# A change to a kernel

A Trainium2 kernel in Tile. Each change is traced through the code before it is run; then its result is given, and at the end why.

## The inputs

From the reference program:

~~~python
D_MODEL = 2048
BATCH = 1
SEQ = 256
DEPTH = 2
S5_WIDTH = D_MODEL
S5_GROUP = 16
S5_GROUPS = S5_WIDTH // S5_GROUP
S5_STATE = 64
S5_DT_MIN = 1e-3
S5_DT_MAX = 1e-1
ATT_HEADS = 16
ATT_HEAD_DIM = D_MODEL // ATT_HEADS
Q_LORA = 512
KV_LORA = 512
IDX_HEADS = 16
IDX_DIM = 128
IDX_TOPK = 256
Q_BLOCK = 128
DSA_IN_WIDTH = Q_LORA + KV_LORA + IDX_DIM + IDX_HEADS
REL_BUCKETS = 32
REL_MAX_DIST = 128
MOE_GROUPS = 4
MOE_PER_GROUP = 8
MOE_EXPERTS = MOE_GROUPS * MOE_PER_GROUP
MOE_TOPK = 2
MOE_FF = 256
DN_ALPHA = (2 * DEPTH) ** 0.25
DN_BETA = (8 * DEPTH) ** -0.25
N_S5_LAYERS = (DEPTH + 1) // 2
N_DSA_LAYERS = DEPTH // 2
LN_EPS = 1e-5
RMS_EPS = 1e-6
kernel_name = "hybrid_s5_dsa_hmoe_deepnorm"
~~~

The reference program's inputs, by name, type and shape:

~~~text
x: float32 [1, 256, 2048]
rel_bias: float32 [32, 16]
s5_w_in: float32 [1, 2048, 2048]
s5_a_re: float32 [1, 128, 64]
s5_a_im: float32 [1, 128, 64]
s5_log_dt: float32 [1, 128]
s5_b_re: float32 [1, 128, 64, 16]
s5_b_im: float32 [1, 128, 64, 16]
s5_c_re: float32 [1, 128, 16, 64]
s5_c_im: float32 [1, 128, 16, 64]
s5_d: float32 [1, 128, 16]
s5_w_glu: float32 [1, 2048, 2048]
s5_w_out: float32 [1, 2048, 2048]
dsa_w_in: float32 [1, 2048, 1168]
dsa_q_norm: float32 [1, 512]
dsa_kv_norm: float32 [1, 512]
dsa_w_uq: float32 [1, 512, 2048]
dsa_w_qidx: float32 [1, 512, 2048]
dsa_w_uk: float32 [1, 16, 128, 512]
dsa_w_uv: float32 [1, 16, 512, 128]
dsa_w_out: float32 [1, 2048, 2048]
moe_w_group: float32 [2, 2048, 4]
moe_b_group: float32 [2, 4]
moe_w_expert: float32 [2, 2048, 32]
moe_b_expert: float32 [2, 32]
moe_w_gate: float32 [2, 32, 2048, 256]
moe_w_up: float32 [2, 32, 2048, 256]
moe_w_down: float32 [2, 32, 256, 2048]
ln_mix_g: float32 [2, 2048]
ln_mix_b: float32 [2, 2048]
ln_ffn_g: float32 [2, 2048]
ln_ffn_b: float32 [2, 2048]
~~~

## The kernel

This version passes the check below. Parts that the changes do not touch are left out, as marked.

~~~python
import itertools
import math
from contextlib import ExitStack
import concourse.bass as bass
import concourse.tile as tile
from concourse import mybir
from concourse.bass import ds
from concourse._compat import with_exitstack
F32 = mybir.dt.float32
F32R = mybir.dt.float32r
BF16 = mybir.dt.bfloat16
I32 = mybir.dt.int32
AF = mybir.ActivationFunctionType
OP = mybir.AluOpType
AX = mybir.AxisListType
D = 2048
L = 256
P = 128
KC = D // P
CB = 512
NBLK = D // CB
GP = 16
NST = 64
NPAIR = 64
ALPHA = 4.0 ** 0.25
MAGIC = 1.5 * 2.0 ** 23
# ... lines 27 to 32 stand in the diff
TOPK = 64
NEXP = 32
CAP = 32
WCAP = 64
NQ = NEXP // 4
FF = 256
# ... lines 39 to 43 left out
def dram(ap, offset, dims):
    return bass.AP(tensor=ap.tensor, offset=ap.offset + offset, ap=dims)
@with_exitstack
def kernel_body(ctx: ExitStack, tc: tile.TileContext, A, out):
    nc = tc.nc
    V, S, G, T = nc.vector, nc.scalar, nc.gpsimd, nc.tensor
    const = ctx.enter_context(tc.tile_pool(name="const", bufs=1))
    ringp = ctx.enter_context(tc.tile_pool(name="ring", bufs=RING))
    accp = ctx.enter_context(tc.tile_pool(name="accp", bufs=1, reuse_waits="tile"))
    def mm(o, l, r, start, stop):
        T.matmul(o, l, r, start=start, stop=stop)
    def keep_warm(p, n):
        for _ in range(n):
            mm(p[:, 0:P], ident, ident, True, True)
# ... lines 58 to 61 left out
    def parts(src, dst):
        S.activation(dst[0], src, AF.Copy)
        V.tensor_tensor(dst[1], src, dst[0].bitcast(F32), op=OP.subtract)
# ... lines 65 to 72 left out
    def new_acc():
        accs.append(accp.tile([P, 2, D], F32, name="acc", tag="acc"))
    plan = []
    issued = []
    spare, spare_pool, last_spare = set(), [None], {}
    def issue():
        i = len(issued)
        if i < len(plan):
            t = (spare_pool[0] if i in spare else ringp).tile([P, 4096], F32, name="ring", tag="ring")
            plan[i](t)
            issued.append(t)
    taken = [0]
    def take():
        t = issued[taken[0]]
        taken[0] += 1
        return t
    def col_block(w, cols, rows_p, rows_c):
        def f(t):
            nc.sync.dma_start(t.rearrange("p (c n) -> p c n", c=KC),
                              dram(w, cols, [[rows_p, P], [rows_c, KC], [1, CB // 2]]))
        return f
    between = []
    def w_in_first(t):
        for k in range(2):
            nc.sync.dma_start(t.rearrange("p (c n) -> p c n", c=KC)[:, 8 * k:8 * k + 8],
                              dram(A["s5_w_in"], k * 8 * D, [[KC * D, P], [D, 8], [1, CB // 2]]))
            while between:
                between.pop(0)()
    def w_in_blk(b):
        return col_block(A["s5_w_in"], b * 256, KC * D, D)
    def w_glu_blk(b):
        return col_block(A["s5_w_glu"], b * 256, D, P * D)
    def out_blk(w, b, h):
        def f(t):
            nc.sync.dma_start(t.rearrange("p (c n) -> p c n", c=8),
                              dram(w, h * 8 * P * D + b * CB, [[D, P], [P * D, 8], [1, CB]]))
        return f
    def gb(g, b, i):
        def f(t):
            nc.sync.dma_start(t[:, 0:D], dram(A[g], i * D, [[0, P], [1, D]]))
            nc.sync.dma_start(t[:, D:2 * D], dram(A[b], i * D, [[0, P], [1, D]]))
        return f
# ... lines 115 to 125 stand in the diff
                plan.append(out_blk(A["s5_w_out"], b, h))
        plan.append(gb("ln_mix_g", "ln_mix_b", 0))
    accs = []
    class _Acc:
        def __getitem__(self, k):
            return accs[-1][k]
    acc = _Acc()
    ident = const.tile([P, P], F32, name="ident")
    def iota_diff(t):
        G.iota(t, pattern=[[1, P]], base=0, channel_multiplier=-1, allow_small_or_imprecise_dtypes=True)
    iota_diff(ident)
    V.tensor_scalar(ident, ident, 0.0, None, op0=OP.is_equal)
    def bucket_runs():
# ... lines 139 to 143 left out
        arr = [int(b[max(255 - i, 0)]) for i in range(384)]
        runs, st = [], 0
        for i in range(1, 385):
            if i == 384 or arr[i] != arr[st]:
                runs.append((st, i, arr[st]))
                st = i
        return runs
    lnp = ctx.enter_context(tc.tile_pool(name="lnp", bufs=1))
    drp = ctx.enter_context(tc.tile_pool(name="dad", bufs=1, space=bass.MemoryType.DRAM))
    scr = drp.tile([HEADS, P, 384], F32, name="scr")
    def bias_rows(relT, arr):
# ... lines 155 to 166 stand in the diff
            for c2 in range(2):
                for h in range(2):
                    T.transpose(p[:, c2 * 256 + h * 128:c2 * 256 + (h + 1) * 128], src[:, h, c + c2::KC], ident)
            S.activation(xT[:, c - c0:c - c0 + 2, :], p.rearrange("p (a b) -> p a b", a=2), AF.Copy)
    def s5():
        with ExitStack() as ph:
            big = ph.enter_context(tc.tile_pool(name="s5big", bufs=2, reuse_waits="tile"))
            late = ExitStack()
            prm = late.enter_context(tc.tile_pool(name="s5p", bufs=1, reuse_waits="tile"))
            prep, pbs = ExitStack(), ExitStack()
            keep = pbs.enter_context(tc.tile_pool(name="s5k", bufs=1, side="right", reuse_waits="tile"))
            ppb = pbs.enter_context(tc.tile_pool(name="s5pb", bufs=1, side="right", space=bass.MemoryType.PSUM, reuse_waits="tile"))
            tmp = prep.enter_context(tc.tile_pool(name="s5t", bufs=1, side="right", reuse_waits="tile"))
            pu = ph.enter_context(tc.tile_pool(name="s5u", bufs=1, space=bass.MemoryType.PSUM, reuse_waits="tile"))
            pro = prep.enter_context(tc.tile_pool(name="s5pro", bufs=3, space=bass.MemoryType.PSUM, reuse_waits="tile"))
            def small(name, shape):
                return tmp.tile(shape, F32, name=name)
            are = small("are", [64, 128]); aim = small("aim", [64, 128]); ldt = small("ldt", [64, 2])
            x = big.tile([P, 2, D], F32, name="x", tag="big")
            nc.sync.dma_start(ldt, dram(A["s5_log_dt"], 0, [[2, 64], [1, 2]]))
# ... lines 187 to 193 stand in the diff
                    nc.sync.dma_start(braw[i], dram(A[n], 0, [[P * GP, 64], [GP, P], [1, GP]]))
            between.append(load_b)
            issue()
            tbp = late.enter_context(tc.tile_pool(name="s5tb", bufs=2, reuse_waits="tile"))
            crp = late.enter_context(tc.tile_pool(name="s5c", bufs=3, reuse_waits="tile"))
            cr = {}
            def st_cr(cb, eng):
                cr[cb] = [crp.tile([P, NST], F32, name=f"cr{i}") for i in range(2)]
                for i, n in enumerate(("s5_c_re", "s5_c_im")):
                    eng.dma_start(cr[cb][i], dram(A[n], cb * P * NST, [[NST, P], [1, NST]]))
            for cb in range(3):
# ... lines 205 to 218 stand in the diff
                k = small(name + "k", [64, n]); f = small(name + "f", [64, n]); q = small(name + "q", [64, n])
                e = keep.tile([64, n], F32, name=name + "e"); s = small(name + "s", [64, n])
                si = tmp.tile([64, n], I32, name=name + "si")
                xc = small(name + "x", [64, n])
                fill = list(fill)
                def nxt():
# ... lines 225 to 230 left out
                V.tensor_scalar(k, k, MAGIC, None, op0=OP.subtract)
# ... lines 232 to 248 left out
                    nxt()
                return e, s
            v64 = lambda t: t.rearrange("p (a b) -> p a b", a=2)
            xr = small("xr", [64, 128]); th = small("th", [64, 128])
            phi = small("phi", [64, 128])
            t1 = small("t1", [64, 128]); t2 = small("t2", [64, 128]); fr = small("fr", [64, 128])
# ... lines 255 to 267 stand in the diff
                    S.activation(tb[cb][1][:, j, :], iot, AF.Identity, scale=PHI[:, pr:pr + 1], bias=cmag)
            def st_f(cb):
                V.scalar_tensor_tensor(fl(tb[cb][0]), fl(tb[cb][1]), MAGIC, fl(tb[cb][0]), op0=OP.subtract, op1=OP.subtract)
            keep_warm(pro.tile([P, 512], F32, name="mm"), W_S5[0])
            dt, _ = expm1_exp("dt", ldt, 2, [])
            V.tensor_scalar(are, are, -1e-4, None, op0=OP.min)
            dtb = dt[:, :, None].to_broadcast([64, 2, 64])
            V.tensor_tensor(v64(xr), v64(are), dtb, op=OP.mult)
            V.tensor_tensor(v64(th), v64(aim), dtb, op=OP.mult)
            def angle():
                V.tensor_tensor(fr, phi, t1, op=OP.subtract)
                S.activation(sn, fr, AF.Sin, scale=TWO_PI)
                S.activation(sh, fr, AF.Sin, scale=PI_LO)
            def to_phi():
# ... lines 282 to 288 stand in the diff
            pus = {}
            def st_u(cb, c0=0, c1=KC):
# ... lines 291 to 299 stand in the diff
                    mm(p[:, 0:L], w[:, c, (cb % 2) * 128:(cb % 2 + 1) * 128], xT[:, c, :], c == 0, c == KC - 1)
                if c1 < KC:
# ... lines 302 to 308 stand in the diff
                transpose_x(x, xT, pro, (2 * k,))
                if 2 <= k < 6:
                    st_u(0, 2 * (k - 2), 2 * (k - 1))
            r, em1 = expm1_exp("r", xr, 128, [
                lambda: V.tensor_scalar(phi, th, 1.0 / (2.0 * math.pi), None, op0=OP.mult),
                lambda: V.tensor_scalar(t1, phi, MAGIC, MAGIC, op0=OP.add, op1=OP.subtract),
                lambda: x_tr(0), lambda: x_tr(1), angle, to_phi, lambda: x_tr(2),
                lambda: V.tensor_tensor(den, are, are, op=OP.mult),
                lambda: V.tensor_tensor(t1, aim, aim, op=OP.mult),
                lambda: V.tensor_tensor(den, den, t1, op=OP.add),
                lambda: V.scalar_tensor_tensor(s2, sh, -2.0, sh, op0=OP.mult, op1=OP.mult)])
            zT = big.tile([P, KC, L], F32, name="zT", tag="big")
            pb = [ppb.tile([P, GP, 64], F32, name=f"pb{i}", bufs=1) for i in range(2)]
            def st_pb(i, g):
                for k in range(8 * g, 8 * g + 8):
                    T.transpose(pb[i][:, k, :], braw[i][:, :, k], ident[0:64, 0:64])
# ... lines 325 to 331 left out
            V.tensor_tensor(ni, r, sn, op=OP.mult)
            V.reciprocal(den, den)
            V.scalar_tensor_tensor(nr, s2, 1.0, em1, op0=OP.add, op1=OP.mult)
            V.tensor_tensor(t1, ni, aim, op=OP.mult)
            V.tensor_tensor(nr, nr, s2, op=OP.add)
            V.tensor_tensor(ki, ni, are, op=OP.mult)
            V.tensor_tensor(kr, nr, are, op=OP.mult)
            V.tensor_tensor(t2, nr, aim, op=OP.mult)
            V.tensor_tensor(kr, kr, t1, op=OP.add)
            V.tensor_tensor(ki, ki, t2, op=OP.subtract)
            V.tensor_tensor(kr, kr, den, op=OP.mult)
# ... lines 343 to 442 stand in the diff
                V.scalar_tensor_tensor(y, uT[cb], DD[:, cb:cb + 1], yp[:, 0:L], op0=OP.mult, op1=OP.add)
                S.activation(y2, y, AF.Square, scale=math.sqrt(0.044715))
            def st_g2(cb):
                y, y2, yp = yy[cb]
                V.scalar_tensor_tensor(y2, y2, 1.0, y, op0=OP.add, op1=OP.mult)
                S.activation(y2, y2, AF.Tanh, scale=SQ2PI)
            def st_g3(cb):
# ... lines 450 to 455 stand in the diff
                             start=(cb == 0 and ob % 2 == 0), stop=cb == KC - 1, skip_group_check=True)
            gx = []
            def st_x(c0, c1):
                if c0 == 0:
                    gx.extend((pu.tile([P, 2, L], F32, name="u"), take().rearrange("p (c n) -> p c n", c=KC)))
                for c in range(c0, c1):
# ... lines 462 to 524 stand in the diff
            st_glu(cb - 1, range(NG))
            st_y(cb); st_g1(cb); st_g2(cb); st_g3(cb)
            st_x(14, 15)
            st_glu(cb, range(NG))
            st_x(15, 16)
            for _ in range(NG // 2 + 1):
                issue()
            sT = [big.tile([P, KC, L], F32R, name="sTr", tag="big")]
            tgs = []
# ... lines 534 to 541 stand in the diff
                S.activation(tg, src, AF.Tanh, scale=0.25)
                V.scalar_tensor_tensor(tg, tg, 1.0, zT[:, ob, :], op0=OP.add, op1=OP.mult)
                tgs.append((ob, tg))
            late.close()
            wk = ph.enter_context(tc.tile_pool(name="s5w2", bufs=1, reuse_waits="tile"))
            spl = ph.enter_context(tc.tile_pool(name="s5sp", bufs=3, reuse_waits="tile"))
# ... lines 548 to 555 stand in the diff
                ws[i] = split(spl, ws["w"][:, (i % 8) * 512:(i % 8 + 1) * 512])
                if i % 8 == 7:
                    issue()
            w_split(0)
            todo = [lambda ob=ob: st_sig(ob, gl[ob // 2][:, ob % 2, :]) for ob in range(NG)]
            todo += [lambda ob=ob: st_sig(NG + ob, gx[0][:, ob, :]) for ob in range(2)]
            for c in range(0, KC, 4):
                parts(fl(zT[:, c:c + 4]), [fl(t[:, c:c + 4]) for t in (zr, zl)])
                if c == 0:
# ... lines 565 to 571 stand in the diff
                    for i, (a, b) in enumerate(((0, 0), (0, 1), (1, 0))):
                        for c2 in range(2):
                            for k in range(2):
                                n = c2 * 256 + k * 128
                                T.matmul(pg[:, k, :], ws[8 * o + c // 2][a][:, n:n + 128], (zr, zl)[b][:, c + c2, :],
                                         start=c + c2 + k + i == 0, stop=c + c2 == KC - 1 and i == 2, skip_group_check=True)
# ... lines 578 to 586 stand in the diff
            return out_proj(lambda c, h: [t[:, c, h * 128:(h + 1) * 128] for t in sT], po, spl, todo)()
    def out_proj(parts_of, pmm, spl, todo=()):
        stt = lnp.tile([P, 2, NBLK, 6], F32, name="ln_st")
        w, ws, po, rest, at = {}, {}, {}, list(todo), [0]
        N = 16 * NBLK
        def w_split(i):
            if i >= N:
                return
            if i % 8 == 0:
                w[0] = take().rearrange("p (c n) -> p c n", c=8)
# ... lines 597 to 599 left out
        def evac(b, h):
            bs = slice(b * CB, (b + 1) * CB)
            p = po[b][h]
            rest.append(lambda: V.scalar_tensor_tensor(acc[:, h, bs], acc[:, h, bs], ALPHA, p, op0=OP.mult, op1=OP.add))
            rest.append(lambda: V.bn_stats(stt[:, h, b, :], acc[:, h, bs]))
# ... lines 605 to 614 left out
                    po[b] = [pmm[b % 2].tile([P, 512], F32, name="mm") for _ in range(2)]
# ... lines 616 to 647 left out
    def ln_start(stt):
        if isinstance(stt, tuple):
            stt, gbt = stt
        else:
            gbt = take()
# ... lines 653 to 657 left out
        return mv, ve, gbt[:, 0:D], gbt[:, D:2 * D]
    def layer_norm(stt):
        mv, ve, g, b = ln_start(stt)
        cut = lambda t, q: t.rearrange("p (k c) -> p k c", c=KC)[:, :, 4 * q:4 * q + 4]
        def centre(q, h):
            V.scalar_tensor_tensor(cut(acc[:, h], q), cut(acc[:, h], q), mv[:, h, 0:1], cut(g, q), op0=OP.subtract, op1=OP.mult)
        rs = newton_rsqrt(ve, 2, [lambda q=q, h=h: centre(q, h) for q in range(2) for h in range(2)])
        def shift(q, h):
            V.scalar_tensor_tensor(cut(acc[:, h], q), cut(acc[:, h], q), rs[:, h:h + 1], cut(b, q), op0=OP.mult, op1=OP.add)
        return centre, shift, rs
    def last_norm(stt):
        with ExitStack() as ph:
            one = ph.enter_context(tc.tile_pool(name="fin", bufs=1, reuse_waits="tile"))
            ps = ph.enter_context(tc.tile_pool(name="finp", bufs=1, space=bass.MemoryType.PSUM, reuse_waits="tile"))
# ... lines 672 to 683 left out
            N = CB
            cs = [slice(c, c + N) for c in range(0, D, N)]
            row = ident[0:1, 0:1].to_broadcast([1, P])
            po = []
            for k, s in enumerate(cs):
                po.append(ps.tile([P, N], F32, name=f"po{k}"))
                mm(po[k], row, b[0:1, s], True, False)
            keep_warm(ps.tile([P, N], F32, name="junk"), W_END)
            def centre(h, s):
                V.scalar_tensor_tensor(acc[:, h, s], acc[:, h, s], mv[:, h, 0:1], g[:, s], op0=OP.subtract, op1=OP.mult)
            def store(h, s):
                nc.sync.dma_start(dram(out, h * P * D + s.start, [[D, P], [1, N]]), acc[:, h, s])
# ... lines 696 to 699 left out
            V.tensor_scalar(dg, ident, y[:, 1:2], None, op0=OP.mult)
            def shift(k):
                s = cs[k]
                V.scalar_tensor_tensor(acc[:, 0, s], acc[:, 0, s], y[:, 0:1], b[:, s], op0=OP.mult, op1=OP.add)
# ... lines 704 to 706 left out
            for k, s in enumerate(cs):
                if k > 1:
                    centre(1, s)
                mm(po[k], dg, acc[:, 1, s], False, True)
                S.activation(acc[:, 1, s], po[k], AF.Copy)
# ... lines 712 to 715 left out
    def gu_part(n, li, e, half):
        def f(t):
            for i in range(2):
                nc.sync.dma_start(t[:, i * D:(i + 1) * D],
                                  dram(A[n], (li * NEXP + e + i) * D * FF + half * 8 * FF, [[KC * FF, P], [1, 8 * FF]]))
        return f
    def dn_cols(li, e, half):
        def f(t):
            for j in range(2):
                nc.sync.dma_start(t[:, j * D:(j + 1) * D].rearrange("p (j n) -> p j n", j=2),
                                  dram(A["moe_w_down"], (li * NEXP + e + j) * FF * D + half * 1024,
                                       [[2 * D, P], [D, 2], [1, 1024]]))
        return f
    def dn_all(li, e):
        def f(t):
            nc.sync.dma_start(t, dram(A["moe_w_down"], (li * NEXP + e) * FF * D, [[2 * D, P], [1, 2 * D]]))
        return f
    def plan_moe(li):
        todo = []
        for qd in range(NQ):
            if qd == NQ - 1:
                at_gb = len(todo)
                todo.append(lambda t: None)
            for half in range(2):
                for n in ("moe_w_gate", "moe_w_up"):
                    for i in range(2):
                        todo.append(gu_part(n, li, 4 * qd + 2 * i, half))
            if qd < NQ - 1:
                for e in range(4):
                    todo.append(dn_all(li, 4 * qd + e))
            else:
                for half in range(2):
                    for i in range(2):
                        todo.append(dn_cols(li, 4 * qd + 2 * i, half))
        i = RING - 1
        while i < len(todo):
            spare.add(len(plan) + i)
            last_spare[li] = len(plan) + i
            i += RING + (i + RING < at_gb)
        plan.extend(todo)
    def moe(li, stt):
        with ExitStack() as ph:
            pool = lambda st, n, b, **k: st.enter_context(tc.tile_pool(name=n, bufs=b, reuse_waits="tile", **k))
            PS = dict(space=bass.MemoryType.PSUM)
# ... lines 760 to 763 left out
            prp = pool(pre, "mopre", 1, side="right")
# ... lines 765 to 773 left out
            G.dma_start(wge, dram(A["moe_w_group"], li * D * 4, [[KC * 4, P], [4, KC], [1, 4]]))
            G.dma_start(wex, dram(A["moe_w_expert"], li * D * NEXP, [[KC * NEXP, P], [NEXP, KC], [1, NEXP]]))
            bT = prp.tile([P, KC], F32, name="bT")
            G.dma_start(bT, dram(A["ln_mix_b"], li * D, [[KC, P], [1, KC]]))
            rbias = prp.tile([P, 36], F32, name="rbias")
            G.dma_start(rbias[:, 0:32], dram(A["moe_b_expert"], li * 32, [[0, P], [1, 32]]))
            G.dma_start(rbias[:, 32:36], dram(A["moe_b_group"], li * 4, [[0, P], [1, 4]]))
            S.activation(wr[:, :, 0:32], wex, AF.Copy)
            S.activation(wr[:, :, 32:36], wge, AF.Copy)
# ... lines 783 to 785 left out
            G.tensor_tensor(bw, wr, bT[:, :, None].to_broadcast([P, KC, 36]), op=OP.mult)
            gbr = sm("gbr", [8, 2, 256], F32R); gbl = sm("gbl", [8, 2, 256], F32R)
            id8 = sm("id8", [8, 8], F32R)
            for i, n in enumerate(("ln_ffn_g", "ln_ffn_b")):
                G.dma_start(gb8[:, i], dram(A[n], li * D, [[256, 8], [1, 256]]))
            slot1 = sm("slot1", [P, WCAP])
            G.iota(slot1, pattern=[[1, WCAP]], base=1, channel_multiplier=0, allow_small_or_imprecise_dtypes=True)
            slotp = sm("slotp", [P, 1])
            for j in range(4):
                G.iota(slotp[CAP * j:CAP * j + CAP], pattern=[[1, 1]], base=1, channel_multiplier=1,
                       allow_small_or_imprecise_dtypes=True)
            identb = sm("identb", [P, P], BF16)
            G.tensor_copy(identb, ident)
            trib = sm("trib", [P, P], BF16)
            G.memset(trib, 1.0)
            G.affine_select(trib, trib, pattern=[[1, P]], compare_op=OP.is_gt, fill=0.0, base=0, channel_multiplier=-1)
            oneb = sm("oneb", [P, P], BF16)
            G.memset(oneb, 1.0)
            gl = sm("gl", [P, 2, 16]); el = sm("el", [P, 2, 40])
            rp = sm("rp", [P, 2, 2, 8]); gr8 = sm("gr8", [P, 2, 8])
            for t in (gl, el, rp, gr8):
                G.memset(t, PAD)
            G.tensor_copy(id8, ident[0:8, 0:8])
            G.tensor_copy(gbr, gb8)
            G.tensor_tensor(gbl, gb8, gbr.bitcast(F32), op=OP.subtract)
            sbw = prp.tile([P, 36], F32, name="sbw")
            xT += [prp.tile([P, 4, L], F32, name=f"xT{i}") for i in range(1, 4)]
            xr = one.tile([P, 2, D], F32R, name="xr")
            xl = one.tile([P, 2, D], F32R, name="xl")
            pl = plg.tile([P, 2, 256], F32, name="pl")
            pjk = pool(pre, "mjk", 2, side="right", **PS)
# ... lines 817 to 825 left out
            keep_warm(pmm.tile([P, 512], F32, name="mm"), 8)
            centre, shift, rs = layer_norm(stt)
# ... lines 828 to 877 left out
            p = pmm.tile([P, 512], F32, name="mm")
# ... lines 879 to 887 left out
            pt = pl.rearrange("p a b -> p (a b)")
# ... lines 889 to 920 left out
            wk = pool(ph, "mow", 2)
# ... lines 922 to 930 left out
            def xs_tile():
                return wk.tile([P, KC, P], F32, name="xs")
            def gather(ohr, q, xs):
                p = pmm.tile([P, 512], F32, name="mm")
# ... lines 935 to 943 left out
                p = pmm.tile([P, 512], F32, name="mm")
# ... lines 945 to 954 left out
            def act_part(gu, g):
                sg = wk.tile([P, FF], F32, name="sg", bufs=1)
                S.activation(sg, gu[:, 0:FF], AF.Silu)
                hh = wk.tile([P, FF], F32, name="hh", bufs=1)
# ... lines 959 to 961 left out
                p = pmm.tile([P, 512], F32, name="mm")
# ... lines 963 to 969 left out
                    p = pmm.tile([P, 512], F32, name="mm")
# ... lines 971 to 989 left out
            def scatter(y, sc, b, h, first=False):
                ps = psc.tile([P, 512], F32, name="ps")
# ... lines 992 to 1008 left out
                p = pmm.tile([P, 512], F32, name="mm")
# ... lines 1010 to 1071 left out
                            p = pmm.tile([P, 512], F32, name="mm")
# ... lines 1073 to 1117 left out
            for qd in range(NQ):
# ... lines 1119 to 1133 left out
                hh = act_part(gu, gsl[qd])
# ... lines 1135 to 1176 left out
    def dsa(stt):
        att = 128.0 ** -0.5
        spans = ((0, 0, 128), (1, 128, 384))
        with ExitStack() as ph:
            pool = lambda st, n, b, **k: st.enter_context(tc.tile_pool(name=n, bufs=b, reuse_waits="tile", **k))
            PS = dict(space=bass.MemoryType.PSUM)
# ... lines 1183 to 1192 left out
            for h, a, b in spans:
                G.affine_select(cpen[:, a:b], cpen[:, a:b], pattern=[[-1, b - a]], compare_op=OP.is_ge, fill=NEG,
                                base=h * 128, channel_multiplier=1)
# ... lines 1196 to 1198 left out
            ki = one.tile([P, 2, 144], F32, name="ki")
            CUTS = (0, 390, 780, 1168)
            ps = ExitStack()
            ptr = pool(ph, "dtr", 2, **PS)
            pj = pool(ps, "dpj", 1, **PS)
            pp = [[pj.tile([P, 512], F32, name=f"pj{h}{i}") for h in range(2)] for i in range(3)]
# ... lines 1205 to 1275 left out
            wk = pool(ph, "daw", 2)
# ... lines 1277 to 1327 left out
            rs = st_rs(todo[2:])
# ... lines 1329 to 1335 left out
                p = pmm.tile([P, 512], F32, name="mm")
# ... lines 1337 to 1410 left out
                p2 = [(pmm, poo)[o % 2].tile([P, 512], F32, name="mm") for _ in range(2)]
# ... lines 1412 to 1426 left out
            hk, uk, sc, pe, pt, sms, wu = {}, {}, {}, {}, {}, {}, {}
# ... lines 1428 to 1450 left out
                p = pmm.tile([P, 512], F32, name="mm")
# ... lines 1452 to 1475 left out
            def st_pt(hd):
                p = poo.tile([P, 512], F32, name="mm")
                for i in range(3):
                    T.transpose(p[:, i * 128:(i + 1) * 128], pe[hd][:, i * 128:(i + 1) * 128], ident)
                pt[hd] = wk.tile([P, 384], F32, name="pT")
                V.tensor_copy(pt[hd], p[:, 0:384])
            def st_o(hd):
                po = poo.tile([P, 512], F32, name="mm")
# ... lines 1484 to 1538 left out
def kernel(**inputs):
# ... lines 1540 to 1551 left out
    for i, (shape, dtype) in enumerate(_OUTS):
        dt = _mybir.dt.from_np(_np.dtype(dtype))
        outs.append(nc.dram_tensor(f"out_{i}_dram", shape, dt, kind="ExternalOutput").ap())
# ... lines 1555 to 1559 left out
~~~

## The check

Each version is built for the chip and then run in the instruction-level simulator with its race detector on. The run must end, and the outputs must be finite and agree with the reference within bounds. A version can fail by a data race, a semaphore race, a deadlock, NaN or inf, wrong values, a read of memory that it has not written, or a refusal by the build. The simulator fills memory that was never written with NaN and refuses most reads of bytes that still belong to an earlier tile. Tile gives a tile its slot at its first write; tiles of one tag take their slots in the order in which the code first writes them, while other ready work may be reordered; a deadlock over slots is found when the kernel is built.

## Change 1, to the kernel above

~~~diff
--- before.py
+++ after.py
@@ -27,6 +27,7 @@
 TWO_PI = 6.2831850051879883
 PI_LO = TWO_PI / 2
 SQ2PI = math.sqrt(2.0 / math.pi)
+C2 = L // 2
 LN_EPS = 1e-5
 RMS_EPS = 1e-6
 HEADS = 16
@@ -115,11 +116,12 @@
     def plan_s5():
         plan.append(w_in_first)
         plan.append(w_in_blk(1))
-        for b in range(4):
+        plan.append(w_in_blk(2))
+        for b in range(2):
             plan.append(w_glu_blk(b))
+        for b in range(3, 8):
+            plan.append(w_in_blk(b))
         for b in range(2, 8):
-            plan.append(w_in_blk(b))
-        for b in range(4, 8):
             plan.append(w_glu_blk(b))
         for b in range(4):
             for h in range(2):
@@ -155,12 +157,13 @@
         G.dma_start(relT, dram(A["rel_bias"], 0, [[1, HEADS], [HEADS, 32]]))
         for s0, s1, b in bucket_runs():
             G.tensor_copy(arr[:, s0:s1], relT[:, b:b + 1].to_broadcast([HEADS, s1 - s0]))
-        G.dma_start(scr, arr[:, None, :].to_broadcast([HEADS, P, 384]))
-    def load_x(dst, between=None):
+    def bias_out(arr, k):
+        G.dma_start(scr[:, 32 * k:32 * k + 32], arr[:, None, :].to_broadcast([HEADS, 32, 384]))
+    def load_x(dst, between=None, apart=P * D, step=D):
         for h in range(2):
             if h and between:
                 between()
-            nc.sync.dma_start(dst[:, h], dram(A["x"], h * P * D, [[D, P], [1, D]]))
+            nc.sync.dma_start(dst[:, h], dram(A["x"], h * apart, [[step, P], [1, D]]))
     def transpose_x(src, xT, pool, cs, c0=0):
         for c in cs:
             p = pool.tile([P, 512], F32, name="mm")
@@ -187,7 +190,7 @@
             def small_loads():
                 nc.sync.dma_start(are, dram(A["s5_a_re"], 0, [[128, 64], [1, 128]]))
                 nc.sync.dma_start(aim, dram(A["s5_a_im"], 0, [[128, 64], [1, 128]]))
-            load_x(x, small_loads)
+            load_x(x, small_loads, D, 2 * D)
             braw = [small(f"braw{i}", [64, P, GP]) for i in range(2)]
             def load_b():
                 for i, n in enumerate(("s5_b_re", "s5_b_im")):
@@ -205,14 +208,18 @@
                 st_cr(cb, nc.sync)
             for _ in range(RING - 1):
                 issue()
-            iot = prm.tile([P, L], F32, name="iot")
-            G.iota(iot, pattern=[[1, L]], base=0, channel_multiplier=0, allow_small_or_imprecise_dtypes=True)
+            iot = prm.tile([P, C2], F32, name="iot")
+            G.iota(iot, pattern=[[2, C2]], base=0, channel_multiplier=0, allow_small_or_imprecise_dtypes=True)
             cmag = prm.tile([P, 1], F32, name="cmag"); V.memset(cmag, MAGIC)
             chpi = prm.tile([P, 1], F32, name="chpi"); V.memset(chpi, math.pi / 2)
             par = prm.tile([P, 2], F32, name="par")
             V.tensor_reduce(par[:, 0:1], ident.rearrange("p (a b c) -> p a b c", a=4, b=2)[:, :, 0, :],
                             axis=AX.XY, op=OP.add)
             V.tensor_scalar(par[:, 1:2], par[:, 0:1], -1.0, 1.0, op0=OP.mult, op1=OP.add)
+            bd = prm.tile([P, P], F32, name="bd")
+            bdr = prm.tile([P, 8], F32, name="bdr")
+            V.tensor_reduce(bdr, ident.rearrange("p (a b) -> p a b", a=8), axis=AX.X, op=OP.add)
+            G.tensor_copy(bd.rearrange("p (a b) -> p a b", a=8), bdr[:, :, None].to_broadcast([P, 8, 16]))
             warm = small("warm", [1, 1])
             S.activation(warm, cmag[0:1], AF.Silu)
             def expm1_exp(name, x, n, fill):
@@ -255,13 +262,13 @@
             sn = small("sn", [64, 128]); sh = small("sh", [64, 128])
             s2 = small("s2", [64, 128]); nr = small("nr", [64, 128]); ni = small("ni", [64, 128])
             den = small("den", [64, 128]); kr = keep.tile([64, 128], F32, name="kr"); ki = keep.tile([64, 128], F32, name="ki")
-            pp = prm.tile([P, 5, 64], F32, name="pp")
-            RR, PHI, KR, KI, DD = (pp[:, i, :] for i in range(5))
+            pp = prm.tile([P, 10, 64], F32, name="pp")
+            RR, PHI, KR, KI, AI, AR, NAI, KR2, KI2, DD = (pp[:, i, :] for i in range(10))
             tb = {}
             fl = lambda t: t.rearrange("p a b -> p (a b)")
             def st_km(cb, j0=0, j1=4):
                 if j0 == 0:
-                    tb[cb] = [tbp.tile([P, 4, L], F32, name=n) for n in ("ang", "kk")]
+                    tb[cb] = [tbp.tile([P, 4, C2], F32, name=n) for n in ("ang", "kk")]
                 for j in range(j0, j1):
                     pr = 4 * cb + j
                     S.activation(tb[cb][0][:, j, :], iot, AF.Copy, scale=PHI[:, pr:pr + 1])
@@ -282,7 +289,7 @@
                 pt = pro.tile([P, 512], F32, name="mm")
                 T.transpose(pt[:, 64:128], phi, ident[0:64, 0:64])
                 V.tensor_copy(PHI, pt[:, 64:128])
-            NG = 8
+            NG = 4
             gl = []
             win, wgl = {}, {}
             uT, bt, ct, ec, gg = {}, {}, {}, {}, {}
@@ -291,9 +298,6 @@
                 if c0 == 0:
                     if cb % 2 == 0:
                         win[cb // 2] = take().rearrange("p (c n) -> p c n", c=KC)
-                        if cb == 2:
-                            for i in range(NG // 2):
-                                wgl[i] = take().rearrange("p (c n) -> p c n", c=KC)
                     pus[cb] = pu.tile([P, 512], F32, name="u")
                 w, p = win[cb // 2], pus[cb]
                 for c in range(c0, c1):
@@ -302,7 +306,7 @@
                     return
                 if cb % 2 == 1:
                     issue()
-                uT[cb] = wk.tile([P, L], F32, name="uT", bufs=3)
+                uT[cb] = wk.tile([P, L], F32, name="uT", bufs=4)
                 S.activation(uT[cb], p[:, 0:L], AF.Copy)
             xT = big.tile([P, KC, L], F32, name="xT", tag="big")
             def x_tr(k):
@@ -343,100 +347,138 @@
             V.tensor_tensor(ki, ki, den, op=OP.mult)
             st_f(0)
             pt = pro.tile([P, 512], F32, name="mm")
-            for i, q in ((0, r), (2, kr), (3, ki)):
+            for i, q in enumerate((r, kr, ki, ni, nr)):
                 T.transpose(pt[:, i * 64:(i + 1) * 64], q, ident[0:64, 0:64])
-            V.tensor_copy(pp[:, 0, :], pt[:, 0:64])
-            V.tensor_copy(pp[:, 2:4, :], pt[:, 128:256].rearrange("p (a b) -> p a b", a=2))
-            E = accp.tile([P, 2, 64, 2, GP], F32, name="E", tag="acc")
-            G.memset(E[:, :, 0:16], 0.0)
-            G.memset(E[:, :, 16:64], 0.0)
+            V.tensor_copy(pp[:, 2:5, :], pt[:, 64:256].rearrange("p (a b) -> p a b", a=3))
+            V.tensor_scalar(AR, pt[:, 256:320], 1.0, None, op0=OP.add)
+            S.activation(RR, pt[:, 0:64], AF.Square)
+            S.activation(NAI, pt[:, 192:256], AF.Copy, scale=-1.0)
+            E = accp.tile([P, 2, 2, 64, GP], F32, name="E", tag="acc")
             prep.close()
             wk = late.enter_context(tc.tile_pool(name="s5w", bufs=2, reuse_waits="tile"))
-            d16 = wk.tile([16, 128], F32, name="d16", tag="y", bufs=1)
+            w1 = wk.tile([P, 64], F32, name="w1", tag="y", bufs=1)
+            w2 = wk.tile([P, 64], F32, name="w2", tag="y2", bufs=1)
+            V.tensor_tensor(KR2, KR, AR, op=OP.mult)
+            V.tensor_tensor(w1, KI, NAI, op=OP.mult)
+            V.tensor_tensor(KI2, KR, AI, op=OP.mult)
+            V.tensor_tensor(w2, KI, AR, op=OP.mult)
+            V.tensor_tensor(KR2, KR2, w1, op=OP.add)
+            V.tensor_tensor(KI2, KI2, w2, op=OP.add)
+            d16 = wk.tile([16, 128], F32, name="d16", bufs=1)
             G.dma_start(d16, dram(A["s5_d"], 0, [[128, 16], [1, 128]]))
             def make_E(q, n=1):
                 sl, w = slice(16 * q, 16 * (q + n)), 16 * n
-                mt = [wk.tile([P, 4, L], F32, name=f"p{i}", tag=f"p{i}", bufs=1).rearrange("p a b -> p (a b)")[:, 0:GP * w].rearrange(
+                mt = [wk.tile([P, 4, C2], F32, name=f"p{i}", tag=f"p{i}", bufs=1).rearrange("p a b -> p (a b)")[:, 0:GP * w].rearrange(
                     "p (b c) -> p b c", b=GP) for i in range(4)]
-                krb = KR[:, None, sl].to_broadcast([P, GP, w])
-                kib = KI[:, None, sl].to_broadcast([P, GP, w])
-                for i, (k, c) in enumerate(((0, krb), (1, kib), (0, kib), (1, krb))):
-                    V.tensor_tensor(mt[i], pb[k][:, :, sl], c, op=OP.mult)
-                for hh in range(2):
-                    ps = slice(64 * hh, 64 * hh + 64)
-                    vv = [m[ps].rearrange("p a b -> p b a") for m in mt]
-                    V.tensor_tensor(E[ps, 0, sl, hh, :], vv[0], vv[1], op=OP.subtract)
-                    V.tensor_tensor(E[ps, 1, sl, hh, :], vv[2], vv[3], op=OP.add)
-            bias_rows(wk.tile([HEADS, 32], F32, name="relT", tag="y2", bufs=1),
-                      wk.tile([HEADS, 384], F32, name="arr", tag="ct", bufs=3))
+                for s, (k0, k1) in enumerate(((KR2, KI2), (KR, KI))):
+                    krb = k0[:, None, sl].to_broadcast([P, GP, w])
+                    kib = k1[:, None, sl].to_broadcast([P, GP, w])
+                    for i, (k, c) in enumerate(((0, krb), (1, kib), (0, kib), (1, krb))):
+                        V.tensor_tensor(mt[i], pb[k][:, :, sl], c, op=OP.mult)
+                    vv = [m.rearrange("p a b -> p b a") for m in mt]
+                    V.tensor_tensor(E[:, s, 0, sl, :], vv[0], vv[1], op=OP.subtract)
+                    V.tensor_tensor(E[:, s, 1, sl, :], vv[2], vv[3], op=OP.add)
+            arr = wk.tile([HEADS, 384], F32, name="arr", bufs=1)
+            bias_rows(wk.tile([HEADS, 32], F32, name="relT", bufs=1), arr)
             ps, gs_ = ExitStack(), ExitStack()
             pbx = ps.enter_context(tc.tile_pool(name="s5bx", bufs=1, space=bass.MemoryType.PSUM, reuse_waits="tile"))
-            py = pu2 = ps.enter_context(tc.tile_pool(name="s5y", bufs=1, space=bass.MemoryType.PSUM, reuse_waits="tile"))
+            py = ps.enter_context(tc.tile_pool(name="s5y", bufs=1, space=bass.MemoryType.PSUM, reuse_waits="tile"))
             def st_ec(cb):
                 ec[cb] = [wk.tile([P, 2, NST], F32, name=f"ec{i}") for i in range(2)]
                 for i in range(2):
                     for j in range(2):
                         S.activation(ec[cb][i][:, j, :], cr[cb][i], AF.Copy, scale=par[:, j:j + 1])
-            def st_tr(cb, p=None):
-                if p is None:
-                    p = pu.tile([P, 512], F32, name="u")
+            ebs = [prm.tile([P, 4, 4, 2, GP], F32, name=f"eb{i}") for i in range(3)]
+            for t in ebs:
+                G.memset(t, 0.0)
+            def st_eb(cb):
+                for hh in range(2):
+                    h = slice(64 * hh, 64 * hh + 64)
+                    G.tensor_copy(ebs[cb % 3][h, :, :, hh, :], E[h, :, :, 4 * cb:4 * cb + 4].rearrange("p s i q k -> p (s i) q k"))
+            def both(cb, s, i):
+                return ebs[cb % 3][:, 2 * s + i].rearrange("p q h k -> p (q h k)")
+            ptc, k0 = {}, {}
+            def st_tr(cb):
+                p = ptr.tile([P, 512], F32, name="te")
+                for s in range(2):
+                    for i in range(2):
+                        n = (2 * s + i) * 128
+                        T.transpose(p[:, n:n + 128], both(cb, s, i), ident)
+                pc = ptc[cb] = ptr.tile([P, 512], F32, name="tc")
                 for i in range(2):
-                    T.transpose(p[:, i * 128:(i + 1) * 128],
-                                E[:, i, 4 * cb:4 * cb + 4].rearrange("p a b c -> p (a b c)"), ident)
-                    T.transpose(p[:, 256 + i * 128:256 + (i + 1) * 128], ec[cb][i].rearrange("p a b -> p (a b)"), ident)
-                bt[cb] = wk.tile([P, 2, P], F32, name="bt")
-                S.activation(bt[cb], p[:, 0:256].rearrange("p (a b) -> p a b", a=2), AF.Copy)
-                ct[cb] = wk.tile([P, 3, P], F32, name="ct", bufs=3)
-                S.activation(ct[cb][:, 0, :], p[:, 256:384], AF.Copy)
-                S.activation(ct[cb][:, 1:3, :], p[:, 256:512].rearrange("p (a b) -> p a b", a=2), AF.Copy, scale=-1.0)
+                    T.transpose(pc[:, i * 128:(i + 1) * 128], ec[cb][i].rearrange("p a b -> p (a b)"), ident)
+                ct[cb] = wk.tile([P, 2, 2, P], F32, name="ct", bufs=4)
+                S.activation(ct[cb][:, 1, 0, :], pc[:, 0:128], AF.Copy)
+                S.activation(ct[cb][:, 1, 1, :], pc[:, 128:256], AF.Copy, scale=-1.0)
+                bt[cb] = wk.tile([P, 2, 2, P], F32, name="bt", bufs=2)
+                S.activation(bt[cb].rearrange("p a b c -> p (a b c)"), p, AF.Copy)
+            def st_k0(cb):
+                for i in range(2):
+                    mm(ptc[cb][:, 256:384], both(cb, 1, i), ct[cb][:, 1, i, :], i == 0, i == 1)
+            def st_ca(cb):
+                t = wk.tile([P, 2, P], F32, name="ca", bufs=1).rearrange("p a (q k) -> p a q k", q=4)
+                c = [ct[cb][:, 1, i, :].rearrange("p (q k) -> p q k", q=4)[:, None].to_broadcast([P, 2, 4, 32]) for i in range(2)]
+                o = ct[cb][:, 0].rearrange("p a (q k) -> p a q k", q=4)
+                f = [pp[:, j:j + 2, 4 * cb:4 * cb + 4][:, :, :, None].to_broadcast([P, 2, 4, 32]) for j in (5, 4)]
+                V.tensor_tensor(o, c[0], f[0], op=OP.mult)
+                V.tensor_tensor(t, c[1], f[1], op=OP.mult)
+                V.tensor_tensor(o, o, t, op=OP.add)
+            def st_k0e(cb):
+                k0[cb] = wk.tile([P, P], F32, name="k0", bufs=3)
+                V.tensor_tensor(k0[cb], ptc[cb][:, 256:384], bd, op=OP.mult)
             def st_sc(cb):
                 ang, kk = map(fl, tb[cb])
                 S.activation(kk, ang, AF.Abs)
                 S.activation(ang, ang, AF.Sin, scale=-TWO_PI)
                 S.activation(kk, kk, AF.Sin, scale=-TWO_PI, bias=chpi)
             bx = {}
-            def st_bu(cb, b2):
-                bx[cb, b2] = pbx.tile([P, 2, 2, L], F32, name="bx")
+            def st_bu(cb, q0):
+                if q0 == 0:
+                    bx[cb] = pbx.tile([P, 4, 2, C2], F32, name="bx")
+                p = bx[cb]
                 for i in range(2):
-                    for j in range(2):
-                        q = 2 * b2 + j
-                        rs = slice(32 * q, 32 * q + 32)
-                        mm(bx[cb, b2][:, j, i, :], bt[cb][rs, i, :], uT[cb][rs, :], True, True)
-            def st_in(cb, b2):
-                if b2 == 0:
-                    gg[cb] = [wk.tile([P, 4, L], F32, name=n, bufs=1) for n in ("gr", "gi")]
-                t = [wk.tile([P, 2, L], F32, name=n, bufs=1) for n in ("t1", "t2")]
-                sl = slice(2 * b2, 2 * b2 + 2)
-                st, ctb = (tb[cb][i][:, sl, :] for i in range(2))
-                gr, gi = (gg[cb][i][:, sl, :] for i in range(2))
-                br, bi = bx[cb, b2][:, :, 0, :], bx[cb, b2][:, :, 1, :]
+                    for s in range(2):
+                        for q in (q0, q0 + 2):
+                            rs = slice(32 * q, 32 * q + 32)
+                            mm(p[:, q, i, :], bt[cb][rs, s, i, :], uT[cb][rs, s * C2:(s + 1) * C2], s == 0, s == 1)
+            def st_in(cb):
+                gg[cb] = [wk.tile([P, 4, C2], F32, name=n, bufs=1) for n in ("gr", "gi")]
+                t = [wk.tile([P, 4, C2], F32, name=n, bufs=1) for n in ("t1", "t2")]
+                st, ctb = tb[cb]
+                gr, gi = gg[cb]
+                br, bi = bx[cb][:, :, 0, :], bx[cb][:, :, 1, :]
                 V.tensor_tensor(gr, br, ctb, op=OP.mult)
                 V.tensor_tensor(t[0], bi, st, op=OP.mult)
                 V.tensor_tensor(t[1], br, st, op=OP.mult)
                 V.tensor_tensor(gi, bi, ctb, op=OP.mult)
                 V.tensor_tensor(fl(gr), fl(gr), fl(t[0]), op=OP.add)
                 V.tensor_tensor(fl(gi), fl(gi), fl(t[1]), op=OP.subtract)
-            def st_scan(cb, b2):
-                for j in range(2 * b2, 2 * b2 + 2):
+            def st_scan(cb):
+                for j in range(4):
                     pr = 4 * cb + j
-                    rb = RR[:, pr:pr + 1].to_broadcast([P, L])
+                    rb = RR[:, pr:pr + 1].to_broadcast([P, C2])
                     for g in gg[cb]:
                         V.tensor_tensor_scan(g[:, j, :], rb, g[:, j, :], 0.0, op0=OP.mult, op1=OP.add)
             prods = {}
             def st_p(cb):
                 st, ctb = map(fl, tb[cb])
                 gr, gi = map(fl, gg[cb])
-                p = [wk.tile([P, 4, L], F32, name=f"p{i}", tag=f"p{i}", bufs=1) for i in range(4)]
-                for i, (a, b) in enumerate(((gr, ctb), (gi, st), (gr, st), (gi, ctb))):
-                    V.tensor_tensor(fl(p[i]), a, b, op=OP.mult)
+                p = [wk.tile([P, 4, C2], F32, name=f"p{i}", tag=f"p{i}", bufs=1) for i in range(4)]
+                V.tensor_tensor(fl(p[0]), gr, ctb, op=OP.mult)
+                V.scalar_tensor_tensor(fl(p[1]), gi, -1.0, st, op0=OP.mult, op1=OP.mult)
+                V.tensor_tensor(fl(p[2]), gr, st, op=OP.mult)
+                V.tensor_tensor(fl(p[3]), gi, ctb, op=OP.mult)
                 prods[cb] = p
             yy = {}
             def st_y(cb):
                 yp = py.tile([P, 512], F32, name="yp")
-                for i, ci in enumerate((0, 1, 2, 2)):
-                    for q in range(4):
-                        mm(yp[32 * q:32 * q + 32, 0:L], ct[cb][:, ci, 32 * q:32 * q + 32], prods[cb][i][:, q, :],
-                           i == 0, i == 3)
+                T.matmul(yp[:, 0:C2], k0[cb], uT[cb][:, 0:C2], start=True, stop=False, skip_group_check=True)
+                for i in range(4):
+                    for s in range(2):
+                        for q in range(4):
+                            o, m = yp[32 * q:32 * q + 32], prods[cb][i][:, q, :]
+                            T.matmul(o[:, C2:L] if s else o[:, 1:C2], ct[cb][:, s, i // 2, 32 * q:32 * q + 32],
+                                     m if s else m[:, 0:C2 - 1], start=False, stop=i == 3, skip_group_check=True)
                 yy[cb] = [wk.tile([P, L], F32, name="y", tag="y", bufs=1), wk.tile([P, L], F32, name="y2", bufs=1), yp]
             def st_g1(cb):
                 y, y2, yp = yy[cb]
@@ -450,6 +492,9 @@
                 y, y2, yp = yy[cb]
                 V.scalar_tensor_tensor(zT[:, cb, :], y2, 1.0, y, op0=OP.add, op1=OP.mult)
             def st_glu(cb, obs):
+                if not wgl:
+                    for i in range(NG // 2):
+                        wgl[i] = take().rearrange("p (c n) -> p c n", c=KC)
                 for ob in obs:
                     w = wgl[ob // 2]
                     T.matmul(gl[ob // 2][:, ob % 2, :], w[:, cb, (ob % 2) * 128:(ob % 2 + 1) * 128], zT[:, cb, :],
@@ -462,63 +507,78 @@
                     for k in range(2):
                         T.matmul(gx[0][:, k, :], gx[1][:, c, k * 128:(k + 1) * 128], zT[:, c, :],
                                  start=c + k == 0, stop=c == KC - 1, skip_group_check=True)
-            make_E(0)
+            make_E(0, 2)
+            st_eb(0)
             st_ec(0)
             st_sc(0)
             st_u(0, 8, KC)
-            make_E(1)
-            pt = py.tile([P, 512], F32, name="yp")
-            st_tr(0, pt)
-            st_bu(0, 0)
+            st_u(1)
             pt = py.tile([P, 512], F32, name="yp")
             T.transpose(pt[:, 0:16], d16, ident[0:16, 0:16])
             V.tensor_copy(DD[:, 0:16], pt[:, 0:16])
+            st_eb(1)
+            st_eb(2)
+            make_E(2, 2)
+            pbs.close()
+            ptr = gs_.enter_context(tc.tile_pool(name="s5tr", bufs=1, side="right", space=bass.MemoryType.PSUM, reuse_waits="tile"))
+            pgl = gs_.enter_context(tc.tile_pool(name="s5g", bufs=1, side="right", space=bass.MemoryType.PSUM, reuse_waits="tile"))
+            gl += [pgl.tile([P, 2, L], F32, name=f"gl{i}") for i in range(NG // 2)]
+            st_tr(0)
             st_km(1)
-            st_ec(1); st_u(1, 0, 8)
+            st_ec(1)
+            st_u(2, 0, 8)
+            st_bu(0, 0)
+            st_k0(0)
+            st_bu(0, 1)
+            st_ca(0)
+            st_k0e(0)
+            st_tr(1)
+            st_u(2, 8, KC)
             for cb in range(KC):
                 nx = cb + 2
-                st_in(cb, 0)
+                st_in(cb)
                 if cb:
                     st_y(cb - 1)
+                if cb + 1 < KC:
+                    st_k0(cb + 1)
+                    st_bu(cb + 1, 0)
                 if cb > 1:
-                    st_glu(cb - 2, range(0, NG // 2))
-                st_bu(cb, 1)
-                if cb == 0:
-                    st_u(1, 8, KC); st_tr(1)
+                    st_glu(cb - 2, range(NG))
+                elif cb + 1 < KC:
+                    st_u(cb + 3, 0, 8)
+                if cb + 1 < KC:
+                    st_bu(cb + 1, 1)
                 if cb:
                     st_g1(cb - 1)
                 if cb + 1 < KC:
-                    st_f(cb + 1); st_sc(cb + 1)
-                st_scan(cb, 0)
+                    st_f(cb + 1)
+                    st_sc(cb + 1)
+                st_scan(cb)
                 if cb:
                     st_g2(cb - 1)
+                if cb + 1 < KC:
+                    st_ca(cb + 1)
+                    st_k0e(cb + 1)
                 if nx < KC:
                     st_ec(nx)
-                    st_u(nx)
-                else:
-                    st_x(*((0, 9) if nx == KC else (9, 14)))
-                st_in(cb, 1)
+                    if nx + 1 < KC and cb > 1:
+                        st_u(nx + 1, 0, 8)
+                    st_tr(nx)
+                    if nx + 1 < KC:
+                        st_u(nx + 1, 8, KC)
+                if nx + 1 >= KC:
+                    st_x(*((0, 6), (6, 12), (12, 14))[nx + 1 - KC])
                 if cb:
                     st_g3(cb - 1)
-                if cb + 1 < KC:
-                    st_bu(cb + 1, 0)
-                if nx < KC:
-                    st_tr(nx)
                 if nx + 1 < KC:
                     st_cr(nx + 1, G)
+                    st_eb(nx + 1)
                 if nx == KC:
                     new_acc()
                     load_x(accs[-1])
-                st_scan(cb, 1)
-                if cb == 0:
-                    make_E(2, 2)
+                if 4 <= cb < 8:
+                    bias_out(arr, cb - 4)
                 st_p(cb)
-                if cb == 1:
-                    pbs.close()
-                    pgl = gs_.enter_context(tc.tile_pool(name="s5g", bufs=1, side="right", space=bass.MemoryType.PSUM, reuse_waits="tile"))
-                    gl += [pgl.tile([P, 2, L], F32, name=f"gl{i}") for i in range(NG // 2)]
-                if cb > 1:
-                    st_glu(cb - 2, range(NG // 2, NG))
                 if nx < KC:
                     st_km(nx)
             cb = KC - 1
@@ -534,8 +594,10 @@
             def st_sig(ob, src):
                 if tgs:
                     o1, t1 = tgs.pop()
-                    S.activation(sT[0][:, o1], t1, AF.Copy, scale=0.25)
-                    V.scalar_tensor_tensor(sT[1][:, o1], t1, 0.25, sT[0][:, o1].bitcast(F32), op0=OP.mult, op1=OP.subtract)
+                    t1 = t1.rearrange("p (s c) -> p s c", s=2)
+                    o = [t[:, o1].rearrange("p (c s) -> p s c", s=2) for t in sT]
+                    S.activation(o[0], t1, AF.Copy, scale=0.25)
+                    V.scalar_tensor_tensor(o[1], t1, 0.25, o[0].bitcast(F32), op0=OP.mult, op1=OP.subtract)
                 if src is None:
                     return
                 tg = wk.tile([P, L], F32, name="tg", tag="tg", bufs=3)
@@ -548,8 +610,9 @@
             sT.append(wk.tile([P, KC, L], F32R, name="sTl"))
             zr, zl = (wk.tile([P, KC, L], F32R, name=n) for n in ("zr", "zl"))
             ws = {}
+            NO = (KC - NG - 2) // 2
             def w_split(i):
-                if i >= 24:
+                if i >= 8 * NO:
                     return
                 if i % 8 == 0:
                     ws["w"] = take()
@@ -565,7 +628,7 @@
                     w_split(1)
             ps.close()
             pmm = ph.enter_context(tc.tile_pool(name="s5mm", bufs=3, space=bass.MemoryType.PSUM, reuse_waits="tile"))
-            for o in range(3):
+            for o in range(NO):
                 pg = pmm.tile([P, 2, L], F32, name="mm")
                 for c in range(0, KC, 2):
                     w_split(8 * o + c // 2 + 2)
@@ -578,9 +641,9 @@
                     if todo:
                         todo.pop(0)()
                 todo += [lambda ob=ob, k=k, pg=pg: st_sig(ob + k, pg[:, k, :]) for k in range(2) for ob in (NG + 2 + 2 * o,)]
-                if o == 2:
+                if o == NO - 1:
                     todo.append(lambda: st_sig(0, None))
-                if o == 1:
+                if o == NO - 2:
                     gs_.close()
                     po = [ph.enter_context(tc.tile_pool(name=f"s5po{i}", bufs=2, side="right", space=bass.MemoryType.PSUM,
                                                         reuse_waits="tile")) for i in range(2)]
~~~

### Trace

1. The hunks, in order:
- `C2 = L // 2`, a constant (128).
- `plan_s5` reorders the ring weights: in 0, 1, 2, glu 0, 1, in 3 to 7, glu 2 to 7.
- `bias_out` cuts the `scr` store into four. `load_x` gains `apart`/`step`, and the S5 load takes even rows for h=0 and odd rows for h=1.
- `iot` counts 0, 2, ..., 254. New in `prm`: `bd`, `bdr`, `ebs`, and `pp` with 10 rows.
- `NG` is 4, `uT` has bufs=4, and the takes of `wgl` move into `st_glu`.
- `E` becomes `[P,2,2,64,GP]`. New helpers: `st_eb`, `st_k0`, `st_ca`, `st_k0e`; `st_bu`, `st_in`, `st_scan`, `st_p`, `st_y` are rewritten.
- The prologue and loop are reordered, with a new pool `ptr`. `st_sig` restores time order, and `NO` is 5.

2. Recurrence. With v_c = A·B·u(2c) + B·u(2c+1), the state is X_c = A²X_{c-1} + v_c. `RR` is `Square` of r. The angle is PHI times 2c, so each step turns by 2·phi. `nr` is (1+s2)·em1 + s2 = r·cos − 1, and `AR` adds 1.0. The transposes fill columns r 0:64, kr 64:128, ki 128:192, ni 192:256, nr 256:320. `pp[:, 2:5]` takes 64:256 as KR, KI, AI, which agrees with the name order. KR2 = KR·AR + KI·NAI and KI2 = KR·AI + KI·AR are the complex product.

3. Outputs. y(2c+1) = C·X_c and y(2c) = C·A·X_{c-1} + C·B·u(2c). `ct[:,1]` holds (Cr, −Ci). In `st_ca`, j=5 gives factors (AR, NAI) and j=4 gives (AI, AR). Row 0 is Cr·AR − Ci·AI. Row 1 is −Cr·AI − Ci·AR, minus the imaginary part of CA. `st_p` puts the minus into p1, so the row pairing `i // 2` is right. The shift `o[:, 1:C2]` against `m[:, 0:C2 - 1]` gives X_{c-1}.

4. Is k0 the right block? `both(cb, 1, i)` is [state, in channel] and `ct` is [state, out channel]. States are shared over q, so blocks off the diagonal hold nonsense. `bd` is one only where both channels lie in the same group of 16, and `st_k0e` multiplies by it. As lhsT, `k0` maps in channel to out channel.

5. PSUM bits of `yp`. The `k0` matmul has start=True over 128 partitions and columns 0:128. The Trainium skill's page on PSUM says such a matmul clears the bits of the whole bank on every quadrant it writes. Columns 128:256 therefore start clear: i=0, s=1 overwrites there, and i=1 to 3 add. Columns 1:128 have set bits and add. Column 0 keeps k0 alone, as X_{-1}=0 requires.

6. PSUM bits of `bx`. `[P,4,2,C2]` is 4096 bytes, two banks: q 0, 1 in the first and q 2, 3 in the second. Trip i=0: s=0 starts q=0 (bank 0) and q=2 (bank 1), then s=1 adds to both. The i=1 start clears bits only after the i=0 sums are complete. Likewise q=1 starts after q=0 is finished. No open group is cleared.

7. Could two row tiles write one bank at once? Inside one `st_bu` call, q0 and q0+2 lie in different banks. Between the calls with 0 and 1 stand `st_k0(0)` at the start, `st_u(cb + 3, 0, 8)` for cb 0 and 1, and `st_glu` afterwards: full-height matmuls that use every row group. A scheduler that moved them could bring q=0 next to q=1, but `st_glu(cb - 2)` reads a `zT` finished one trip earlier and its weights are resident, so it is ready. This remains a small risk.

8. PSUM count. At first `pu` 1, `pro` 3, `pb` 4: 8 banks. After `prep.close()`: pu 1, bx 2, yp 1, pb 4: 8. After `pbs.close()`: te 1, tc 1, gl 2 replace pb: 8. Later `pmm` takes the 3 banks of `ps`, and `po` takes 4 after `gs_.close()` at o=3. The six first `todo` entries that read gl and gx are popped by the eight pops of o=0.

9. `tc` with one slot: `st_tr(0)`, `st_k0(0)`, `st_k0e(0)`, then `st_tr(1)`. In trip cb, `st_k0(cb + 1)` and `st_k0e(cb + 1)` precede `st_tr(nx)`. There is no cycle. The start in columns 256:384 clears bits, not the C transposes.

10. Ring. Takes: win0, win1 (`st_u(2)`), win2 (`st_u(4)` at cb=1), glu0, glu1 at cb=2, win3 at cb=3, through win7 at cb=11, then glu2 at cb=13. That equals the plan. Is enough issued? At cb=2 five takes face RING+2 issues. RING is in lines left out, but the former code needed RING+1 ≥ 6 at its own six takes. The glu tiles now pin two slots instead of four. At the end RING+8+3+5 issues face 16 takes, balanced. Outputs are ob 0 to 3, 4 and 5, 6 to 15.

11. SBUF slots. `uT`: trip cb writes cb+3 after `st_g1(cb - 1)`, leaving four live, equal to bufs. At cb=0 the live ones are 0 to 3. `ct` has three live of four. `k0` at most three. `bt[cb + 2]` is written after `st_bu(cb + 1, 1)`. `ebs[(cb+3) % 3]` is rewritten after both readers of cb. `p0`..`p3` are reused after `st_y(cb - 1)`. No slot waits on later work.

12. Unwritten bytes? The memset of `E` is gone, yet `make_E(0, 2)` and `make_E(2, 2)` write pairs 0:32 and 32:64 for both s and both parts on all partitions. `st_eb` 0 to 2 read pairs 0:12, and `st_eb(8)` comes at cb=5. The zero halves of `ebs` come from `G.memset(t, 0.0)` and stay untouched. `new_acc()` at cb=14 follows the last `st_eb(15)` at cb=12.

13. Space. `wk` was about 41.5 KiB and is now about 40.6 (ct 8, p 8, bt 4, uT 4, gr/gi 4, t1/t2 4, others 8.6). `tbp` drops 8 KiB, and `prm` grows about 7.3. The total does not grow.

14. Time order. `zT` columns stay even-then-odd through the GLU, which acts per column. `st_sig` writes through `"p (c s) -> p s c"`, giving 2c+s. `load_x(accs[-1])` uses the default steps, so the residual is natural. The trailing `st_sig(0, None)` flushes the last tile.

15. Legality. `st_eb` touches SBUF only, with starts 0 and 64. Each `st_in` multiply has one PSUM input. `bias_out` covers k 0 to 3 at cb 4 to 7 before `late.close()`. `s` and `i` of `E` merge, with strides 2048 and 1024. The `st_ca` operands have three free dims.

16. Weighing: no fault follows from the printed lines. The riskiest access is the `yp` accumulation without a start in the odd half, closed by the `k0` matmul with `start=True` over the full bank. What remains is the row-tile adjacency of step 7 and unseen lines. The forecast is that the version passes.

Verdict before the run: it passes the check (chance of passing: 83 in 100).

### Result

The version failed with a data race.

~~~text
PsumBankConflict: PSUM bank conflict (core 0): PE WRITE(bx_576) and the earlier PE WRITE(bx_576) both use PSUM bank 1, partitions 0-31, and nothing orders them: the earlier instruction is PE instruction #148 and engine PE is only synchronized with PE instructions through #133. PSUM collision: two Tensor Engine matmuls from different row tiles (stationary operands at SBUF partitions 0 and 32, tiling mode 32x128) write the same PSUM bank quadrant (partitions 0-127 and 0-127) without ordering. The PE array runs different row tiles of one tiling mode concurrently; on trn2 this is NRT error 1004 (PSUM_COLLISION) at 4 or more fp32 columns per matmul and silently wrong sums at 1-2 columns.
Prior Instruction I-583 :  PE Matmult out=[dt.float32@bx_576_set+128:[[1024, 128], [1, 128]]] in=[dt.float32@uT_482_set+128:[[256, 32], [1, 128]], dt.float32@bt_549_set+384:[[512, 32], [1, 128]]] start_tensor_calc=False stop_tensor_calc=True tile_size=(32, 128) tile_position=(0, 0) 
Current Instruction I-587 :  PE Matmult out=[dt.float32@bx_576_set+256:[[1024, 128], [1, 128]]] in=[dt.float32@uT_482_set+8192:[[256, 32], [1, 128]], dt.float32@bt_549_set+16384:[[512, 32], [1, 128]]] start_tensor_calc=True stop_tensor_calc=False tile_size=(32, 128) tile_position=(32, 0) 
~~~

## Trying a fix

Step 7 named this adjacency: prior I-583 ends q=0 (+128, tile_position (0, 0)), current I-587 starts q=1 (+256, (32, 0)), both in bank 1. The two `st_k0` matmuls supply no wait. PE needs a real dependency between `st_bu` halves; a DVE copy touching both banks supplies it.

~~~diff
--- before.py
+++ after.py
@@ -437,4 +437,6 @@
                     bx[cb] = pbx.tile([P, 4, 2, C2], F32, name="bx")
                 p = bx[cb]
+                if q0:
+                    V.tensor_copy(p[:, 1::2, :, 0:1], p[:, 0::2, :, 0:1])
                 for i in range(2):
                     for s in range(2):
~~~

The copy reads finished sums of q=0 and q=2 and writes one column of each q=1 and q=3 region, which the later matmuls overwrite with start=True. Those matmuls must wait for the copy, and it waits for the first half. Successive `bx` tiles are separated by the reads of `st_in`. No slot or bank is added. The strided four-dimensional operand and faults further on remain the risks. Chance of passing: 77 in 100.

The patched version passed the check.

The run confirms that ordering the two `st_bu` halves was enough for the check; the patched version was not run on a chip. The patch cures the fault: the matmuls of q 1 and 3 now wait for VectorE, and the copy for q 0 and 2. It makes PE wait for VectorE between the halves. The forecast's "writes one column of each q=1 and q=3 region" is false: `:` covers both i, so two columns each.

## Why change 1 failed

The Trainium skill's PSUM page has software order matmuls of different row tiles that write one bank and quadrant; the collision raises an error at 4 or more columns, and each `bx` matmul here writes C2. This pair was not run on a chip. Before the change, `[P, 2, 2, L]` gave each q of a call its own bank, and the second call's new tile waited for `st_in`'s reads.

The trace in hindsight. Step 7 found the right pair of q, then dismissed it: "This remains a small risk." It counted the full-height matmuls that stand between the two `st_bu` calls, but showed no wait there, and the race detector does not count standing between them in the code as an ordering.

Step 7 ran its readiness argument only for `st_glu`. Step 16 then said "no fault follows from the printed lines" and named `yp` as the riskiest access.

A comparison with the removed lines would have raised the alarm: the change halved the bytes per q and merged both calls into one tile, and so lost both the separate banks and the wait between the calls.

To carry over. When a change shrinks or merges a PSUM tile written by matmuls whose operands span only some of the 128 rows, list the row tiles that land in each 2 KiB bank and quadrant. If one gets two, look for a real wait between them and do not count a full-height matmul that merely stands between them in the code.
